# Rework of the second feed-forward's closing stage: the last 128 tokens finished in token-major layout, with matching weight, constant and output layouts

A Trainium2 kernel in Tile, reviewed for correctness before it was run.

## The reference

~~~python
import jax
import jax.numpy as jnp
from jax import lax
import numpy as np
D_MODEL = 1024
BATCH = 1
SEQ = 512
DEPTH = 1
HEAD_DIM = 64
MIX_WIDTH = D_MODEL
NSA_HEADS = MIX_WIDTH // 2 // HEAD_DIM
NSA_KV_HEADS = 2
SWA_HEADS = MIX_WIDTH // 2 // HEAD_DIM
SWA_KV_HEADS = 2
CMP_BLOCK = 32
CMP_STRIDE = 16
CMP_HIDDEN = 256
SEL_BLOCK = 64
SEL_TOPK = 16
SEL_Q_CHUNK = 64
NSA_WINDOW = 512
SWA_WINDOW = 128
BAND_BLOCK = 128
N_NSA_BRANCHES = 3
D_FF = 2816
NORM_EPS = 1e-6
NEG_INF = -1e30
FORCE_SCORE = 1e9
ATTN_SCALE = HEAD_DIM ** -0.5
PROJ_SPLITS = (NSA_HEADS * HEAD_DIM, 2 * N_NSA_BRANCHES * NSA_KV_HEADS * HEAD_DIM, N_NSA_BRANCHES * NSA_HEADS, SWA_HEADS * HEAD_DIM, 2 * SWA_KV_HEADS * HEAD_DIM)
PROJ_WIDTH = sum(PROJ_SPLITS)
kernel_name = "hybrid_nsa_swa_sink_macaron_alibi"
def alibi_slopes(n_heads, n_groups):
    slopes = 2.0 ** (-8.0 * np.arange(1, n_heads + 1) / n_heads)
    return jnp.asarray(slopes.reshape(n_groups, n_heads // n_groups), jnp.float32)
def rmsnorm(x, g):
    xf = x.astype(jnp.float32)
    y = xf * lax.rsqrt(jnp.mean(xf * xf, axis=-1, keepdims=True) + NORM_EPS)
    return (y * g.astype(jnp.float32)).astype(x.dtype)
def swiglu(x, w_in, w_out):
    gate, up = jnp.split(x @ w_in, 2, axis=-1)
    return (jax.nn.silu(gate) * up) @ w_out
def banded_attention(q, k, v, slopes, window, sinks=None):
    B, T, G, R, D = q.shape
    nb = T // BAND_BLOCK
    n_prev = -(-(window - 1) // BAND_BLOCK)
    pad = n_prev * BAND_BLOCK
    kw_len = (n_prev + 1) * BAND_BLOCK
    kp = jnp.pad(k, ((0, 0), (pad, 0), (0, 0), (0, 0))).reshape(B, nb + n_prev, BAND_BLOCK, G, D)
    vp = jnp.pad(v, ((0, 0), (pad, 0), (0, 0), (0, 0))).reshape(B, nb + n_prev, BAND_BLOCK, G, D)
    kw = jnp.concatenate([kp[:, j:j + nb] for j in range(n_prev + 1)], axis=2)
    vw = jnp.concatenate([vp[:, j:j + nb] for j in range(n_prev + 1)], axis=2)
    qb = q.reshape(B, nb, BAND_BLOCK, G, R, D)
    s = jnp.einsum('bnqgrd,bnkgd->bngrqk', qb, kw) * ATTN_SCALE
    t_pos = np.arange(nb)[:, None] * BAND_BLOCK + np.arange(BAND_BLOCK)[None, :]
    s_pos = np.arange(nb)[:, None] * BAND_BLOCK - pad + np.arange(kw_len)[None, :]
    dist = t_pos[:, :, None] - s_pos[:, None, :]
    mask = jnp.asarray((dist >= 0) & (dist < window) & (s_pos[:, None, :] >= 0))
    bias = -slopes[None, :, :, None, None] * jnp.asarray(dist, jnp.float32)[:, None, None]
    s = jnp.where(mask[:, None, None], s + bias, NEG_INF)
    if sinks is not None:
        sink = jnp.broadcast_to(sinks[None, None, :, :, None, None], s.shape[:-1] + (1,))
        p = jax.nn.softmax(jnp.concatenate([s, sink], axis=-1), axis=-1)[..., :-1]
    else:
        p = jax.nn.softmax(s, axis=-1)
    o = jnp.einsum('bngrqk,bnkgd->bnqgrd', p, vw)
    return o.reshape(B, T, G, R, D)
def compress_blocks(kr, pos, w1, b1, w2):
    B, T, G, D = kr.shape
    nc = (T - CMP_BLOCK) // CMP_STRIDE + 1
    idx = np.arange(nc)[:, None] * CMP_STRIDE + np.arange(CMP_BLOCK)[None, :]
    blk = kr[:, idx] + pos[None, None, :, None, :]
    flat = blk.transpose(0, 1, 3, 2, 4).reshape(B, nc, G, CMP_BLOCK * D)
    return jax.nn.gelu(flat @ w1 + b1) @ w2
def selected_attention(q, k, v, sel_idx, slopes):
    B, T, G, R, D = q.shape
    ns = T // SEL_BLOCK
    n_sel = sel_idx.shape[-1]
    nq = T // SEL_Q_CHUNK
    kb = k.reshape(B, ns, SEL_BLOCK, G, D).transpose(0, 3, 1, 2, 4)
    vb = v.reshape(B, ns, SEL_BLOCK, G, D).transpose(0, 3, 1, 2, 4)
    qc = q.reshape(B, nq, SEL_Q_CHUNK, G, R, D).transpose(1, 0, 2, 3, 4, 5)
    ic = sel_idx.reshape(B, nq, SEL_Q_CHUNK, G, n_sel).transpose(1, 0, 2, 3, 4)
    tc = jnp.arange(T).reshape(nq, SEL_Q_CHUNK)
    b_ix = jnp.arange(B)[:, None, None, None]
    g_ix = jnp.arange(G)[None, None, :, None]
    def chunk(args):
        qx, ix, tx = args
        kg = kb[b_ix, g_ix, ix]
        vg = vb[b_ix, g_ix, ix]
        s = jnp.einsum('bcgrd,bcgkld->bcgrkl', qx, kg) * ATTN_SCALE
        spos = ix[..., None] * SEL_BLOCK + jnp.arange(SEL_BLOCK)
        dist = tx[None, :, None, None, None] - spos
        mask = (dist >= 0)[:, :, :, None]
        bias = -slopes[None, None, :, :, None, None] * dist.astype(jnp.float32)[:, :, :, None]
        s = jnp.where(mask, s + bias, NEG_INF)
        C = qx.shape[1]
        p = jax.nn.softmax(s.reshape(B, C, G, R, n_sel * SEL_BLOCK), axis=-1).reshape(s.shape)
        return jnp.einsum('bcgrkl,bcgkld->bcgrd', p, vg)
    o = lax.map(chunk, (qc, ic, tc))
    return o.transpose(1, 0, 2, 3, 4, 5).reshape(B, T, G, R, D)
def nsa_group(q, kc_raw, vc_raw, ks, vs, kw, vw, gate_logits, ck_pos, ck_w1, ck_b1, ck_w2, cv_pos, cv_w1, cv_b1, cv_w2, slopes):
    B, T, G, R, D = q.shape
    kc = compress_blocks(kc_raw, ck_pos, ck_w1, ck_b1, ck_w2).astype(jnp.float32)
    vc = compress_blocks(vc_raw, cv_pos, cv_w1, cv_b1, cv_w2).astype(jnp.float32)
    nc = kc.shape[1]
    blk_end = np.arange(nc) * CMP_STRIDE + CMP_BLOCK - 1
    dist_c = np.arange(T)[:, None] - blk_end[None, :]
    mask_c = jnp.asarray(dist_c >= 0)
    s = jnp.einsum('btgrd,bcgd->bgrtc', q, kc) * ATTN_SCALE
    s = jnp.where(mask_c, s - slopes[:, :, None, None] * jnp.asarray(dist_c, jnp.float32), NEG_INF)
    p_cmp = jnp.where(mask_c, jax.nn.softmax(s, axis=-1), 0.0)
    o_cmp = jnp.einsum('bgrtc,bcgd->btgrd', p_cmp, vc)
    ns = T // SEL_BLOCK
    c_start = np.arange(nc) * CMP_STRIDE
    s_start = np.arange(ns) * SEL_BLOCK
    overlap = np.clip(np.minimum(c_start[:, None] + CMP_BLOCK, s_start[None, :] + SEL_BLOCK) - np.maximum(c_start[:, None], s_start[None, :]), 0, None) / CMP_BLOCK
    p_slc = jnp.einsum('bgrtc,cs->btgs', p_cmp, jnp.asarray(overlap, jnp.float32))
    cur = np.arange(T) // SEL_BLOCK
    blk = np.arange(ns)
    valid = jnp.asarray(blk[None, :] <= cur[:, None])[None, :, None, :]
    forced = jnp.asarray((blk[None, :] == 0) | (blk[None, :] == cur[:, None]) | (blk[None, :] == cur[:, None] - 1))[None, :, None, :]
    score = jnp.where(forced, FORCE_SCORE, jnp.where(valid, p_slc, NEG_INF))
    _, sel_idx = lax.top_k(score, min(SEL_TOPK, ns))
    o_slc = selected_attention(q, ks, vs, sel_idx, slopes)
    o_win = banded_attention(q, kw, vw, slopes, NSA_WINDOW)
    g = jax.nn.sigmoid(gate_logits)
    return g[..., 0:1] * o_cmp + g[..., 1:2] * o_slc + g[..., 2:3] * o_win
def hybrid_mixer(xn, w_in, ck_pos, ck_w1, ck_b1, ck_w2, cv_pos, cv_w1, cv_b1, cv_w2, sinks, w_out):
    B, T, _ = xn.shape
    D = HEAD_DIM
    ga, ra = NSA_KV_HEADS, NSA_HEADS // NSA_KV_HEADS
    gb, rb = SWA_KV_HEADS, SWA_HEADS // SWA_KV_HEADS
    proj = (xn @ w_in).astype(jnp.float32)
    offsets = [int(o) for o in np.cumsum(PROJ_SPLITS)[:-1]]
    q_a, kv_a, gate_a, q_b, kv_b = jnp.split(proj, offsets, axis=-1)
    q_a = q_a.reshape(B, T, ga, ra, D)
    kc_raw, vc_raw, ks, vs, kw, vw = [t.reshape(B, T, ga, D) for t in jnp.split(kv_a, 2 * N_NSA_BRANCHES, axis=-1)]
    gate_a = gate_a.reshape(B, T, ga, ra, N_NSA_BRANCHES)
    o_a = nsa_group(q_a, kc_raw, vc_raw, ks, vs, kw, vw, gate_a, ck_pos, ck_w1, ck_b1, ck_w2, cv_pos, cv_w1, cv_b1, cv_w2, alibi_slopes(NSA_HEADS, NSA_KV_HEADS))
    q_b = q_b.reshape(B, T, gb, rb, D)
    k_b, v_b = [t.reshape(B, T, gb, D) for t in jnp.split(kv_b, 2, axis=-1)]
    o_b = banded_attention(q_b, k_b, v_b, alibi_slopes(SWA_HEADS, SWA_KV_HEADS), SWA_WINDOW, sinks.astype(jnp.float32).reshape(gb, rb))
    o = jnp.concatenate([o_a.reshape(B, T, NSA_HEADS * D), o_b.reshape(B, T, SWA_HEADS * D)], axis=-1)
    return o.astype(xn.dtype) @ w_out
def setup_inputs(seed: int = 0) -> dict:
    key = jax.random.key(seed)
    ks = jax.random.split(key, 24)
    L = DEPTH
    def nrm(k, shape, fan_in):
        return jax.random.normal(k, shape, jnp.float32) * fan_in ** -0.5
    def gain(k, shape):
        return 1.0 + 0.1 * jax.random.normal(k, shape, jnp.float32)
    return {
        'x': jax.random.normal(ks[0], (BATCH, SEQ, D_MODEL), jnp.float32),
        'ffn1_norm': gain(ks[1], (L, D_MODEL)),
        'ffn1_w_in': nrm(ks[2], (L, D_MODEL, 2 * D_FF), D_MODEL),
        'ffn1_w_out': nrm(ks[3], (L, D_FF, D_MODEL), D_FF),
        'mix_norm': gain(ks[4], (L, D_MODEL)),
        'w_mix_in': nrm(ks[5], (L, D_MODEL, PROJ_WIDTH), D_MODEL),
        'cmp_k_pos': 0.5 * jax.random.normal(ks[6], (L, CMP_BLOCK, HEAD_DIM), jnp.float32),
        'cmp_k_w1': nrm(ks[7], (L, CMP_BLOCK * HEAD_DIM, CMP_HIDDEN), CMP_BLOCK * HEAD_DIM),
        'cmp_k_b1': 0.02 * jax.random.normal(ks[8], (L, CMP_HIDDEN), jnp.float32),
        'cmp_k_w2': nrm(ks[9], (L, CMP_HIDDEN, HEAD_DIM), CMP_HIDDEN),
        'cmp_v_pos': 0.5 * jax.random.normal(ks[10], (L, CMP_BLOCK, HEAD_DIM), jnp.float32),
        'cmp_v_w1': nrm(ks[11], (L, CMP_BLOCK * HEAD_DIM, CMP_HIDDEN), CMP_BLOCK * HEAD_DIM),
        'cmp_v_b1': 0.02 * jax.random.normal(ks[12], (L, CMP_HIDDEN), jnp.float32),
        'cmp_v_w2': nrm(ks[13], (L, CMP_HIDDEN, HEAD_DIM), CMP_HIDDEN),
        'swa_sinks': 0.5 * jax.random.normal(ks[14], (L, SWA_HEADS), jnp.float32),
        'w_mix_out': nrm(ks[15], (L, MIX_WIDTH, D_MODEL), MIX_WIDTH),
        'ffn2_norm': gain(ks[16], (L, D_MODEL)),
        'ffn2_w_in': nrm(ks[17], (L, D_MODEL, 2 * D_FF), D_MODEL),
        'ffn2_w_out': nrm(ks[18], (L, D_FF, D_MODEL), D_FF),
        'final_norm': gain(ks[19], (D_MODEL,)),
    }
def reference(x, ffn1_norm, ffn1_w_in, ffn1_w_out, mix_norm, w_mix_in, cmp_k_pos, cmp_k_w1, cmp_k_b1, cmp_k_w2, cmp_v_pos, cmp_v_w1, cmp_v_b1, cmp_v_w2, swa_sinks, w_mix_out, ffn2_norm, ffn2_w_in, ffn2_w_out, final_norm):
    h = x
    for l in range(DEPTH):
        h = h + 0.5 * swiglu(rmsnorm(h, ffn1_norm[l]), ffn1_w_in[l], ffn1_w_out[l])
        h = h + hybrid_mixer(rmsnorm(h, mix_norm[l]), w_mix_in[l], cmp_k_pos[l], cmp_k_w1[l], cmp_k_b1[l], cmp_k_w2[l], cmp_v_pos[l], cmp_v_w1[l], cmp_v_b1[l], cmp_v_w2[l], swa_sinks[l], w_mix_out[l])
        h = h + 0.5 * swiglu(rmsnorm(h, ffn2_norm[l]), ffn2_w_in[l], ffn2_w_out[l])
    return rmsnorm(h, final_norm)
_drawn_inputs = setup_inputs
def setup_inputs(seed=0):
    import zlib
    import numpy as np
    out = dict(_drawn_inputs(seed))
    spreads = {}
    factors = {'cmp_k_pos': 5.06, 'cmp_k_b1': 8.0, 'cmp_v_b1': 8.0, 'swa_sinks': 4.455}
    for name, (base, spread) in spreads.items():
        noise = np.random.default_rng([zlib.crc32(name.encode()), seed]).standard_normal(out[name].shape)
        drawn = base * np.exp(spread * noise) if base else spread * noise
        out[name] = jnp.asarray(drawn.astype(out[name].dtype))
    for name, factor in factors.items():
        out[name] = (out[name] * factor).astype(out[name].dtype)
    return out
~~~

## The kernel before

This version passed the check below.

Parts that the change does not touch are left out, as marked.

~~~python
from contextlib import ExitStack
import numpy as np
import concourse.bass as bass
import concourse.tile as tile
from concourse import mybir
from concourse._compat import with_exitstack
F32 = mybir.dt.float32
F32R = mybir.dt.float32r
BF16 = mybir.dt.bfloat16
AF = mybir.ActivationFunctionType
ALU = mybir.AluOpType
AX = mybir.AxisListType
P = 128
T = 512
D = 1024
KB = D // P
DFF = 2816
FB = DFF // P
HD = 64
NCMP = 31
EPS = 1e-6
NEG = -1e33
NB = {"mm": 4, "sc": 3, "pv": 1}
NU, NT8, NTMP, NRAW = 32, 4, 10, 4
NP1, NP2 = 3, 3
ENDS = [2, 6, 10, 14, 18, 22]
SHARE_S, SHARE_N = 2.0, 0.5
C_ID, C_DIST, C_CMP, C_SWA, C_ROW, C_W = 0, 128, 640, 768, 896, 897
S_G1, S_GM, S_G2, S_GF, S_SINK, S_POS, S_B1, S_W = 0, 8, 16, 24, 32, 40, 72, 76
@with_exitstack
def tile_hybrid(ctx, tc, xT, f1_wi, f1_wo, wm_t, wm_n, cw1, cw2, small, wm_oa, wm_ob, wm_oc, f2_wi, f2_wo, const, out):
    nc = tc.nc
    V, A, PE = nc.vector, nc.scalar, nc.tensor
    sb = ctx.enter_context(tc.tile_pool(name="sb", bufs=1))
    psp = ctx.enter_context(tc.tile_pool(name="psp", bufs=1, space=bass.MemoryType.PSUM))
    def f(ap):
        return ap.bitcast(F32)
    def ps(tag="mm"):
        return psp.tile([P, 512], F32, tag=tag, name=tag, bufs=NB[tag])
    wide_ps = ["mm", "sc", "mm", "sc", "sc"]
    turn = [0]
    def ps_any():
        turn[0] += 1
        return ps(wide_ps[turn[0] % 5])
    def flat(dt=F32R):
        return sb.tile([P, 1024], dt, tag="u", name="u", bufs=NU)
    def unit(dt=F32R):
        return flat(dt).rearrange("p (a t) -> p a t", a=2)
    def double(dt=F32):
        return sb.tile([P, 2112], dt, tag="t8", name="t8", bufs=NT8)
    def tmp():
        return sb.tile([P, 512], F32, tag="tmp", name="tmp", bufs=NTMP)
    h = sb.tile([P, KB, 512], F32, tag="h", name="h")
    sm = sb.tile([P, S_W], F32, tag="sm", name="sm")
    nc.scalar.dma_start(sm, small)
    nc.sync.dma_start(h[:, 0:1, :], xT[:, 0:1, :])
    epsc = sb.tile([P, 1], F32, tag="epsc", name="epsc")
    V.memset(epsc, EPS)
    ones = sb.tile([P, P], F32, tag="ones", name="ones")
    V.memset(ones, 1.0)
    mhalf = sb.tile([P, 4], F32, tag="mhalf", name="mhalf")
    V.memset(mhalf, -0.5)
    wake = ps("pv")
    for _ in range(9):
        PE.matmul(wake[:, :P], ones, ones, start=True, stop=True)
    ident = sb.tile([P, P], F32, tag="ident", name="ident")
    rowm = sb.tile([P, 1], F32, tag="rowm", name="rowm")
# ... lines 68 to 73 left out
    def raw_piece():
        if not half:
            t = double()
            half.extend([t[:, 0:1024], t[:, 1024:2048]])
        return half.pop(0)
    def load_next():
        if stream:
            src, n, whole = stream.pop(0)
            raw = raw_piece()
            nc.sync.dma_start(raw[:, :n], src)
            loaded.append((raw, n, whole))
    def split_next():
        if not loaded:
            load_next()
        if loaded:
# ... lines 89 to 91 left out
            else:
                wh, wl = flat(), flat()
                to_parts(raw, wh, wl, slice(0, n))
                split.append((wh, wl))
            load_next()
    def load_ahead():
        while len(loaded) < NRAW and stream:
            load_next()
    def next_w(ahead=1):
        load_ahead()
        if not split:
            split_next()
        w = split.pop(0)
        while len(split) < ahead and (loaded or stream):
            split_next()
        return w
# ... lines 108 to 122 left out
    def parts(k, gcol, xs):
        gc = sm[:, gcol + k : gcol + k + 1]
        u = unit()
        xs.append(u)
        A.activation(u[:, 0, :], h[:, k, :], AF.Copy, scale=gc)
        V.scalar_tensor_tensor(u[:, 1, :], h[:, k, :], gc, f(u[:, 0, :]), op0=ALU.mult, op1=ALU.subtract)
    def squares(k, acc, zero=0.0):
        if k == 0:
            A.activation(acc, h[:, k, :], AF.Square, bias=zero)
        else:
            sq = tmp()
            A.activation(sq, h[:, k, :], AF.Square, bias=zero)
            V.tensor_tensor(acc, acc, sq, op=ALU.add)
    def feed(k, gcol, xs, acc):
        parts(k, gcol, xs)
        squares(k, acc)
    def new_acc():
        return sb.tile([P, 512], F32, tag="acc", name="acc", bufs=1)
    def rstd_col(acc):
        pc = ps("pv")
        for t in range(4):
            PE.matmul(pc[:, t : t + 1], acc[:, t * P : (t + 1) * P], ones[:, 0:1], start=True, stop=True)
        rc = sb.tile([P, 4], F32, tag="rc", name="rc", bufs=2)
        A.activation(rc, pc[:, 0:4], AF.Identity, scale=1.0 / D, bias=epsc[:, 0:1])
        rcol = sb.tile([P, 4], F32, tag="rcol", name="rcol", bufs=2)
        nc.gpsimd.tensor_tensor(rcol, rc, mhalf, op=ALU.pow)
        return rcol
    def rstd_bc(rcol):
# ... lines 151 to 155 left out
        bc = sb.tile([P, 512], F32, tag="bc", name="bc", bufs=1)
        A.copy(bc, pb)
        return bc
    def mm3_steps(o, wh, wl, ks, xs, first, last):
        for q, k in ks:
            c = slice(q * P, (q + 1) * P)
# ... lines 162 to 166 left out
            yield 0.65
    def run(gen):
        for _ in gen:
            pass
# ... lines 171 to 173 left out
    ALLK = [(k, k) for k in range(KB)]
# ... lines 175 to 240 left out
    def sums_of_w(raws, wi, j, WF):
# ... lines 242 to 255 left out
        WF[j, "B11"] = b11[:, 0, :], b11[:, 1, :]
        wh, wl = flat(), flat()
        A.copy(wh, t[:, 0:1024])
        yield
        V.tensor_tensor(t[:, 1536:2048], r[:, 1536:2048], t[:, 512:1024], op=ALU.subtract)
        V.tensor_tensor(wl, t[:, 0:1024], f(wh), op=ALU.subtract)
        halves("T1", "T2", wh, wl)
        wh, wl = flat(), flat()
        A.copy(wh, r[:, 1024:2048])
        yield
        V.tensor_tensor(wl, r[:, 1024:2048], f(wh), op=ALU.subtract)
        halves("B22", "B21", wh, wl)
        wh, wl = flat(), flat()
        A.copy(wh, t[:, 1024:2048])
        yield
        V.tensor_tensor(wl, t[:, 1024:2048], f(wh), op=ALU.subtract)
        halves("T3", "T4", wh, wl)
        if j + 2 < FB:
            raws[j + 2] = load_raw(wi, j + 2)
        yield
    def product(o, w, x, first):
        for k in range(4):
            c = slice(k * P, (k + 1) * P)
            new = first and k == 0
            PE.matmul(o, w[0][:, c], x[k], start=new, stop=False, skip_group_check=not first)
            PE.matmul(o[:, :256], w[1][:, c], x[k][:, 0], start=False, stop=k == 3, skip_group_check=not first)
    def ffn(xs, acc, wi, wo, plain, gnext):
        gcol = S_G1 if gnext is not None else S_G2
        bc = rcol = None
        gs, held = {}, []
        XF = {n: [] for n in ("A11", "A12", "A22", ("S", 1), ("S", 2), ("S", 3), ("S", 4))}
        WF = {}
# ... lines 288 to 291 left out
        def put_g(j, gg):
            u = unit()
            gs[j] = u
            A.copy(u[:, 0, :], gg)
            yield
            V.tensor_tensor(u[:, 1, :], gg, f(u[:, 0, :]), op=ALU.subtract)
            yield
        def gated(j, pg, pu):
            z = tmp()
            V.tensor_tensor(z, pg, bc, op=ALU.mult)
            sg = tmp()
            A.activation(sg, z, AF.Silu)
            yield
            zu = tmp()
            V.tensor_tensor(zu, pu, bc, op=ALU.mult)
            yield
            V.tensor_tensor(zu, zu, sg, op=ALU.mult)
            yield from put_g(j, zu)
        oraw, opiece = [], []
        def out_load():
            if oraw_todo:
                i, j0, j1 = oraw_todo.pop(0)
                raw = tmp()
                nc.sync.dma_start(raw[:, : (j1 - j0) * P], wo[i, :, j0 * P : j1 * P])
                oraw.append((raw, (j1 - j0) * P))
        def out_split():
            if not oraw:
                out_load()
            if oraw:
# ... lines 321 to 325 left out
                out_load()
        starts = [0] + ENDS[:-1]
        oraw_todo = [(i, a, b) for a, b in zip(starts, ENDS) for i in range(KB)]
        def out_w():
            while len(oraw) < 2 and oraw_todo:
                out_load()
            if not opiece:
                out_split()
            w = opiece.pop(0)
            out_split()
            return w
        def out_steps(g):
            j0, j1 = starts[g], ENDS[g]
            def seed(i):
                A.activation(obanks[i % 2], h[:, i, :], AF.Copy, scale=2.0)
            if g == 0:
                seed(0)
            for i in range(KB):
                wh, wl = out_w()
                o = obanks[i % 2]
                if i + 1 < KB:
                    seed(i + 1)
                for q in range(j1 - j0):
                    c = slice(q * P, (q + 1) * P)
                    u = gs[j0 + q]
                    PE.matmul(o, wh[:, c], u[:, 0, :], start=False, stop=False, skip_group_check=True)
                    PE.matmul(o, wh[:, c], u[:, 1, :], start=False, stop=False, skip_group_check=True)
                    PE.matmul(o, wl[:, c], u[:, 0, :], start=False, stop=q == j1 - j0 - 1, skip_group_check=True)
                    yield 0.65
                A.activation(h[:, i, :], o, AF.Copy, scale=0.5)
                if i == KB - 1 and g < len(ENDS) - 2:
                    seed(0)
        def out_next():
            j0, j1 = starts[-1], ENDS[-1]
            for i in range(KB):
                wh, wl = out_w()
                o = ps_any()
                run(mm3_steps(o, wh, wl, [(q, j0 + q) for q in range(j1 - j0)], gs, True, True))
                V.scalar_tensor_tensor(h[:, i, :], o, 0.5, h[:, i, :], op0=ALU.mult, op1=ALU.add)
                feed(i, gnext, nxs, nacc)
                if i == KB // 2:
                    split_next()
        def out_last():
            j0, j1 = starts[-1], ENDS[-1]
            ta, tb = slice(0, 256), slice(256, 512)
            ws = []
            open_ = []
            for n in range(4):
                o = ps("pv" if n == 3 else "sc")
                PE.matmul(o, gs[j0][:, 0, :P], gs[j0][:, 0, :], start=True, stop=True)
                open_.append(o)
            def products(o, i, ts, first):
                wh, wl = ws[i]
                qs = range(j1 - j0)
                for q in qs:
                    c = slice(q * P, (q + 1) * P)
                    u = gs[j0 + q]
                    n, e = first and q == 0, q == qs[-1]
                    PE.matmul(o, wh[:, c], u[:, 0, ts], start=n, stop=False, skip_group_check=not first)
                    PE.matmul(o, wh[:, c], u[:, 1, ts], start=False, stop=False, skip_group_check=not first)
                    PE.matmul(o, wl[:, c], u[:, 0, ts], start=False, stop=e, skip_group_check=not first)
            def add(i, ts, sq):
                if 0 < i < KB - 1:
                    V.tensor_tensor(nacc[:, ts], nacc[:, ts], sq, op=ALU.add)
            for i in range(KB):
                ws.append(out_w())
                o = ps()[:, ta]
                products(o, i, ta, True)
                V.scalar_tensor_tensor(h[:, i, ta], o, 0.5, h[:, i, ta], op0=ALU.mult, op1=ALU.add)
                sq = nacc[:, ta] if i == 0 else tmp()[:, ta]
                A.activation(sq, h[:, i, ta], AF.Square)
                add(i, ta, sq)
                A.activation(h[:, i, ta], h[:, i, ta], AF.Copy, scale=sm[:, S_GF + i : S_GF + i + 1])
                if i % 2 == 1:
                    A.activation(
                        open_[i // 2].rearrange("p (a t) -> p a t", a=2), h[:, i - 1 : i + 1, tb], AF.Copy, scale=2.0
                    )
            half_g = sb.tile([P, KB], F32, tag="half_g", name="half_g")
            V.tensor_scalar(half_g, sm[:, S_GF : S_GF + KB], 0.5, None, op0=ALU.mult)
            norm = last_norm(0, nacc, sq)
            os_ = [open_[i // 2][:, i % 2 * 256 : i % 2 * 256 + 256] for i in range(KB)]
            for n, i in enumerate((0, 2, 4, 6, 1, 3, 5, 7)):
                products(os_[i], i, tb, False)
                sq = nacc[:, tb] if n == 0 else tmp()[:, ta]
                A.activation(sq, os_[i], AF.Square, scale=0.5)
                add(n, tb, sq)
                A.activation(h[:, i, tb], os_[i], AF.Copy, scale=half_g[:, i : i + 1])
                next(norm, None)
            run(last_norm(256, nacc, sq))
        def out_advance(d):
            owed[0] += d
            while owed[0] > 0 and outs:
                t = next(outs[0], None)
                if t is None:
                    outs.pop(0)
                else:
                    owed[0] -= t
            if not outs:
                owed[0] = 0.0
        def side_step(n=1):
            for _ in range(n):
                while side and next(side[0], side) is side:
                    side.pop(0)
        todo = state["squares"]
        early = bool(todo)
        rc_at, bc_at = ((2, 6), (3, 4)) if early else ((0, 3), (1, 1))
        side.append(sums_of_x(xs, gcol, XF))
        done, later = [], []
        def between(n, k):
            nonlocal bc, rcol
            if (n, k) == rc_at:
                rcol = rstd_col(acc)
                if not early:
                    A.activation(late, acc[:, 0:1], AF.Silu)
            elif (n, k) == bc_at:
                bc = rstd_bc(rcol)
# ... lines 442 to 444 left out
        for n in range(2 * plain):
            if early and n < 2:
                if n == 0:
                    two = [(split.pop(0), ps_any()) for _ in range(2)]
                    steps = [mm3_steps(o, wh, wl, ALLK, xs, True, True) for (wh, wl), o in two]
                    for m in (3, 2, 3):
                        for g in steps:
                            for _ in range(m):
                                next(g)
                    for g in steps:
                        run(g)
                    split_next()
                    while todo:
# ... lines 458 to 460 left out
            else:
                wh, wl = next_w(2)
                o = ps_any()
                for k, _ in enumerate(mm3_steps(o, wh, wl, ALLK, xs, True, True)):
                    between(n, k)
                done.append(o)
# ... lines 467 to 472 left out
            if n % 2 == 1:
                held.append((n // 2, *done[-2:]))
            while bc is not None and held:
                fin = gated(*held.pop(0))
                if early and n == 2 * plain - 1:
                    later.append(fin)
                else:
                    run(fin)
        side_step(20)
        obanks = [ps("sc"), ps("pv")]
        for o in obanks:
            PE.matmul(o, xs[0][:, 0, :P], xs[0][:, 0, :], start=True, stop=True)
        outs.append(out_steps(0))
        t1, t2 = slice(0, 256), slice(256, 512)
        banks = [ps() for _ in range(2)]
        for o in banks:
            PE.matmul(o, xs[0][:, 0, :P], xs[0][:, 0, :], start=True, stop=True)
        live = {}
        def joined(z, o):
            A.copy(z, o[:, t2])
            V.tensor_tensor(z, o[:, t1], z, op=ALU.add)
        def piece_of(j, p):
            if p == 1:
                live[j] = ps("sc"), banks[j % 2], None, None, None
                b1, b2 = live[j][:2]
                product(b1, WF.pop((j, "B11")), XF["A11"], True)
                A.copy(b2, b1)
                return
            b1, b2, b3, su, z = live[j]
            if p == 5:
                b3, su, z = ps(), tmp(), tmp()
                live[j] = b1, b2, b3, su, z
                product(b3, WF.pop((j, "T1")), XF["S", 1], True)
                A.copy(su, b3)
            elif p == 6:
                product(b2, WF.pop((j, "T2")), XF["S", 2], False)
                V.tensor_tensor(b3, b2, su, op=ALU.add)
            elif p == 2:
                product(b1, WF.pop((j, "B21")), XF["A12"], False)
# ... lines 512 to 514 left out
            elif p == 7:
                product(b2, WF.pop((j, "T3")), XF["S", 3], False)
                V.tensor_tensor(su, b2, su, op=ALU.add)
                w = tmp()
                joined(w[:, t1], b3)
                V.tensor_tensor(w[:, t2], su[:, t1], su[:, t2], op=ALU.add)
                V.tensor_tensor(w, w, bc, op=ALU.mult)
                live[j] = b1, b2, b3, w, z
            elif p == 4:
                product(b2, WF.pop((j, "T4")), XF["A22"], False)
                joined(z[:, t2], b2)
                V.tensor_tensor(z, z, bc, op=ALU.mult)
                A.activation(z, z, AF.Silu)
                del live[j]
                later.append(finish(j, su, z))
        def finish(j, su, z):
            V.tensor_tensor(su, su, z, op=ALU.mult)
            yield from put_g(j, su)
        order = []
        for j in range(plain, FB):
            order += [(j, 1)] + ([(j - 1, 4)] if j > plain else []) + [(j, p) for p in (5, 6, 2, 3, 7)]
        order.append((FB - 1, 4))
        nacc = new_acc()
        for n, (j, p) in enumerate(order):
            if p == 1 and j + 1 < FB:
                side.append(sums_of_w(raws, wi, j + 1, WF))
            piece_of(j, p)
            while later and next(later[0], later) is later:
                later.pop(0)
            side_step()
            if p == 6 and j in ENDS:
                outs.append(out_steps(ENDS.index(j)))
            out_advance(0.7 if j >= ENDS[-2] else 0.6 if j < ENDS[1] else 1.0)
            if j >= FB - 1 and not side and len(opiece) < 4:
                out_split()
        if gnext is not None:
            use_mixer()
            use_plain(f2_wi, NP2)
            load_ahead()
        for fin in later:
            run(fin)
        for g in outs:
            run(g)
        if gnext is None:
            out_last()
        else:
            out_next()
        return nxs, nacc
    def last_norm(t0, sacc, sq):
        ts = slice(t0, t0 + 256)
        pc = ps()
        for n in range(2):
            PE.matmul(pc[:, n : n + 1], sacc[:, t0 + n * P : t0 + (n + 1) * P], ones[:, 0:1], start=True, stop=False)
            PE.matmul(pc[:, n : n + 1], sq[:, n * P : (n + 1) * P], ones[:, 0:1], start=False, stop=True)
        rc = sb.tile([P, 2], F32, tag="rcl", name="rcl", bufs=2)
        A.activation(rc, pc[:, 0:2], AF.Sqrt, scale=1.0 / D, bias=epsc[:, 0:1])
        V.reciprocal(rc, rc)
        yield
        pb = ps()[:, :256]
        for n in range(2):
            PE.matmul(
                pb[:, n * P : (n + 1) * P], rc[:, n : n + 1].to_broadcast([P, P]), ident, start=True, stop=True
            )
        for k0 in range(0, KB, 2):
            y = tmp().rearrange("p (b t) -> p b t", b=2)
            for k in range(k0, k0 + 2):
                V.tensor_tensor(y[:, k - k0, :], h[:, k, ts], pb, op=ALU.mult)
            nc.sync.dma_start(out[:, k0 : k0 + 2, ts], y)
            yield
    acc = new_acc()
    xs = []
    first = []
    for _ in range(2):
        src, _n, _whole = stream.pop(0)
        raw, wh, wl = raw_piece(), flat(), flat()
        first.append((src, raw, wh, wl))
        split.append((wh, wl))
    def x_in(k, n):
        nc.sync.dma_start(h[:, k : k + n, :], xT[:, k : k + n, :])
    def w_in(j, c):
        nc.sync.dma_start(first[j][1][:, c], first[j][0][:, c])
    def w_parts(j, c):
        to_parts(*first[j][1:], c)
    ca, cb = slice(0, 512), slice(512, 1024)
    nc.scalar.dma_start(first[0][1][:, ca], first[0][0][:, ca])
    late = sb.tile([P, 1], F32, tag="late", name="late")
    A.activation(late, epsc, AF.Silu)
    x_in(1, 2)
    w_in(1, slice(0, 1024))
    x_in(3, 2)
    w_in(0, cb)
    x_in(5, 2)
    x_in(7, 1)
    nc.sync.dma_start(ident, const[:, C_ID : C_ID + P])
    parts(0, S_G1, xs)
    w_parts(0, ca)
    parts(1, S_G1, xs)
    parts(2, S_G1, xs)
    w_parts(1, ca)
    parts(3, S_G1, xs)
    parts(4, S_G1, xs)
    w_parts(0, cb)
    w_parts(1, cb)
    for k in range(5, KB):
        parts(k, S_G1, xs)
    A.activation(late, f(xs[KB - 1][:, 0, 0:1]), AF.Copy, scale=0.0)
    state["squares"] = [(k, acc, late) for k in range(KB)]
    xs, acc = ffn(xs, acc, f1_wi, f1_wo, NP1, S_GM)
    cst = flat(F32)[:, :C_W]
    nc.sync.dma_start(cst, const)
    V.tensor_copy(rowm, cst[:, C_ROW : C_ROW + 1])
    idb = sb.tile([P, P], BF16, tag="idb", name="idb")
    V.tensor_copy(idb, ident)
    swm = sb.tile([P, P], BF16, tag="swm", name="swm")
    V.tensor_copy(swm, cst[:, C_SWA : C_SWA + P])
    tabs, tabs2 = flat(), flat(F32)
    dist = tabs[:, :512]
    V.tensor_copy(dist, cst[:, C_DIST : C_DIST + 512])
    diag = sb.tile([P, P], BF16, tag="diag", name="diag")
    V.tensor_copy(diag, cst[:, C_DIST + 384 : C_DIST + 512])
    dch = sb.tile([P, P], BF16, tag="dch", name="dch")
    V.tensor_copy(dch, cst[:, C_CMP : C_CMP + P])
    dcl = sb.tile([P, P], BF16, tag="dcl", name="dcl")
    V.tensor_tensor(dcl, cst[:, C_CMP : C_CMP + P], dch, op=ALU.subtract)
    def slopes(g):
        if state["slopes"][0] == g:
            return state["slopes"][1]
        a = tabs[:, 512:1024].rearrange("p (r k) -> p r k", r=4)
        b = tabs2[:, 0:256].bitcast(BF16).rearrange("p (r k) -> p r k", r=4)
        for r in range(4):
            V.tensor_scalar(a[:, r, :], ident, 2.0 ** -(g * 4 + r + 1), None, op0=ALU.mult)
            V.tensor_scalar(b[:, r, :], ident, 2.0 ** -(g * 4 + r + 1), None, op0=ALU.mult)
        state["slopes"] = g, (a, b)
        return a, b
    state["slopes"] = None, None
    state["cmp"] = 0
    slopes(1)
    nsink = sb.tile([P, 8], F32, tag="nsink", name="nsink")
    V.tensor_scalar(nsink, sm[:, S_SINK : S_SINK + 8], -1.0, None, op0=ALU.mult)
    lo, hi = slice(0, HD), slice(HD, P)
    def proj(b, o):
        wh, wl = next_w()
        yield from mm3_steps(o, wh, wl, ALLK, xs, True, True)
    CV = sb.tile([P, 2, 2, HD], F32R, tag="cv", name="cv")
    ct = unit()
    zero = ones.unsqueeze(1).to_broadcast([P, 4, P])
    A.activation(CV.rearrange("p g a d -> p (g a d)").rearrange("p (a t) -> p a t", t=P), zero[:, :2], AF.Copy, scale=0.0)
    for a in range(2):
        A.activation(ct[:, a, :].rearrange("p (a t) -> p a t", t=P), zero, AF.Copy, scale=0.0)
    def compressed(kv):
        o = ps()
        yield from proj(kv, o)
        kr = tmp().rearrange("p (g s) -> p g s", g=2)
        for g in range(2):
            rows = slice(g * HD, (g + 1) * HD)
            for par in range(2):
                V.tensor_tensor(
                    kr[par * HD : (par + 1) * HD, g, :],
                    o[rows, :].rearrange("p (s two) -> p two s", two=2)[:, par, :],
                    state["bc"][rows, :].rearrange("p (s two) -> p two s", two=2)[:, par, :],
                    op=ALU.mult,
                )
        fr = unit(F32)
        for mh in range(2):
            c = S_POS + kv * 16 + mh * 8
            V.tensor_tensor(
                fr[:, mh, :].rearrange("p (b m) -> p b m", m=8),
                kr.rearrange("p g (b m) -> p (g b) m", m=8),
                sm[:, c : c + 8].unsqueeze(1).to_broadcast([P, 64, 8]),
                op=ALU.add,
            )
        state["win", kv] = fr
    def network(kv):
        frv = state["win", kv].rearrange("p a (g s) -> p a g s", g=2)
        o = ps()
        w2 = tmp()[:, :P]
        nc.sync.dma_start(w2, cw2[kv])
        hT = tabs2[:, 512 + 124 * kv : 636 + 124 * kv].rearrange("p (c n) -> p c n", c=2)
        for c in range(2):
            oc = o[:, c * 64 : c * 64 + 62]
            for mh in range(2):
                w = next_w()
                for mm in range(8):
# ... lines 698 to 701 left out
                    if mm % 4 == 3:
                        yield 0.86
            b1 = sm[:, S_B1 + kv * 2 + c : S_B1 + kv * 2 + c + 1]
            V.tensor_scalar(hT[:, c, :], oc, b1, None, op0=ALU.add)
        x = hT.rearrange("p c n -> p (c n)")
        y = tmp()[:, :124]
        V.tensor_tensor(y, x, x, op=ALU.mult)
        V.tensor_scalar(y, y, 0.044715, 1.0, op0=ALU.mult, op1=ALU.add)
        V.tensor_tensor(y, y, x, op=ALU.mult)
        V.tensor_scalar(y, y, -50.0, None, op0=ALU.max)
        A.activation(y, y, AF.Exp, scale=-2.0 * (2.0 / np.pi) ** 0.5)
        V.tensor_scalar(y, y, 1.0, None, op0=ALU.add)
        V.reciprocal(y, y)
        V.tensor_tensor(x, x, y, op=ALU.mult)
        state["hT", kv] = hT, w2.rearrange("p (c d) -> p c d", c=2)
    def network_o(kv):
        hT, w2 = state["hT", kv]
        po = ps()
        if kv == 0:
            for c in range(2):
                PE.matmul(po[:HD, :62], w2[:, c, :], hT[:, c, :], start=c == 0, stop=c == 1)
            kc = tmp()
            V.memset(kc[:HD, :64], 0.0)
            V.tensor_copy(
# ... lines 726 to 730 left out
        else:
            vc = tmp()
            V.memset(vc[:32, :128], 0.0)
            for g in range(2):
# ... lines 735 to 744 left out
    KT = []
    SK = []
# ... lines 747 to 771 left out
    VT = []
    ge = sb.tile([P, 4, 24], F32, tag="ge", name="ge")
# ... lines 774 to 801 left out
    Q = {}
# ... lines 803 to 813 left out
    OB = [None] * 8
# ... lines 815 to 818 left out
    def small_t(n, name):
        return sb.tile([P, n], F32, tag="st" + name, name=name, bufs=3)
    def transposed(pl, rows, cols):
# ... lines 822 to 827 left out
        return u
    def put_o(pv, kb0, i):
        low = tmp()
        A.copy(low[lo, :], pv[hi, :])
# ... lines 832 to 837 left out
        for a in range(2):
# ... lines 839 to 842 left out
            V.tensor_tensor(u[:, 1, ts], ob[:, a, :], f(u[:, 0, ts]), op=ALU.subtract)
    def times_values(work, pv, first, last):
        ahead = None
        for n in range(len(work) + 1):
# ... lines 847 to 861 left out
    class Nsa:
        def __init__(self, g, i, br):
            self.g, self.i, self.br = g, i, br
        def scores(self):
            g, i, br = self.g, self.i, self.br
            W = P * (i + 1)
# ... lines 868 to 877 left out
            def soft(o, j, p):
                V.tensor_reduce(nm[:, j : j + 1], o, axis=AX.X, op=ALU.max, negate=True)
                A.activation(p, o, AF.Exp, bias=nm[:, j : j + 1], accum_out=su[:, j : j + 1])
            def bias(o):
                if i == 0:
                    PE.matmul(o, sidb[:, r, :], diag, start=False, stop=True)
# ... lines 884 to 1039 left out
    def advance():
        while fillers:
            name, gen, needs = fillers[0]
            if not all(n in done for n in needs):
                return None
            d = next(gen, None)
            if d is not None:
                return d
            done.add(name)
            fillers.pop(0)
        return None
    def attend(stages):
        owed = [0.0]
        def step(gen, share):
            d = next(gen, None)
            if d is None:
                return False
# ... lines 1057 to 1065 left out
        for s in stages + [None]:
            if s is not None:
                while not all(n in done for n in s.needs):
                    assert advance() is not None or all(n in done for n in s.needs)
            sc = s.scores() if s is not None else iter(())
            ou = prev.outputs() if prev is not None else iter(())
            share = (s or prev).share
            for _ in range(3):
                step(sc, share)
            a = b = True
            while a or b:
                b = step(ou, share)
                a = step(sc, share)
            if prev is not None:
                done.add(prev.name)
            prev = s
    kb, vals = keys(8, "b"), values()
    for _ in ALLK:
        next(kb)
    state["rcol"] = rstd_col(acc)
    for _ in range(8):
        next(vals)
    state["bc"] = rstd_bc(state["rcol"])
    run(kb)
    run(vals)
    run(queries(11))
    run(queries(12))
    piece("q9", queries(9))
    piece("q10", queries(10))
# ... lines 1095 to 1108 left out
    nxs = []
    nacc = new_acc()
    stages = []
    for g in (1, 0):
# ... lines 1113 to 1122 left out
    attend(stages)
    while advance() is not None:
        pass
    run(mix_out((2, 3), True))
    ffn(nxs, nacc, f2_wi, f2_wo, NP2, None)
def _consts():
    c = np.zeros((P, C_W), np.float32)
    c[:, C_ID : C_ID + P] = np.eye(P)
    q = np.arange(P)[:, None]
    d = np.arange(512)[None, :] - 384 - q
    c[:, C_DIST : C_DIST + 512] = np.where(d <= 0, d, NEG)
    for i in range(4):
        dc = 16 * np.arange(32)[None, :] + 31 - (128 * i + q)
        ok = (dc <= 0) & (np.arange(32)[None, :] < NCMP)
        c[:, C_CMP + 32 * i : C_CMP + 32 * i + 32] = np.where(ok, dc, NEG)
    c[:, C_SWA : C_SWA + P] = np.where(np.arange(P)[None, :] > q, 0.0, NEG)
    c[:, C_ROW] = (np.arange(P) >= 31).astype(np.float32)
    return c
def _layout(inp):
    a = {k: np.asarray(v) for k, v in inp.items()}
    con = np.ascontiguousarray
    def kxp(w):
        k = w.shape[0] // P
        return w.reshape(k, P, -1)
    r = {}
    r["xT"] = con(a["x"][0].T.reshape(KB, P, T).transpose(1, 0, 2))
    for n, p, plain in (("f1", "ffn1", NP1), ("f2", "ffn2", NP2)):
        w = a[p + "_w_in"][0].reshape(KB, P, 2, FB, P).transpose(3, 2, 1, 0, 4)
        q = w.reshape(FB, 2, P, 2, 512)
        q = np.stack([q[:, 0, :, 0], q[:, 1, :, 0], q[:, 1, :, 1], q[:, 0, :, 1]], axis=2).reshape(FB, P, 2, 1024)
        r[n + "_wi"] = con(np.concatenate([w[:plain].reshape(plain, 2, P, 1024), q[plain:].transpose(0, 2, 1, 3)]))
        w = a[p + "_w_out"][0].reshape(FB, P, KB, P)
        r[n + "_wo"] = con(w.transpose(2, 1, 0, 3).reshape(KB, P, FB * P))
    w = a["w_mix_in"][0]
    starts = [512, 640, 768, 1024, 0, 128, 256, 384, 1816, 1304, 1432, 1560, 1688]
    r["wm_t"] = con(np.stack([kxp(w[:, s : s + P]).transpose(1, 0, 2).reshape(P, KB * P) for s in starts]))
    gate = w[:, 1280:1304].reshape(D, 2, 4, 3)[:, :, :, [1, 2, 0]].transpose(0, 1, 3, 2).reshape(D, 24)
    n = np.concatenate([w[:, 896:1024], w[:, 1152:1280], w[:, 1944:2072], gate], axis=1)
    r["wm_n"] = con(n.reshape(4, 2, P, 408).transpose(0, 2, 1, 3).reshape(4, P, 816))
    w1 = np.stack([a["cmp_k_w1"][0], a["cmp_v_w1"][0]])
    r["cw1"] = con(w1.reshape(2, 2, 8, P, 2, P).transpose(0, 4, 1, 3, 2, 5).reshape(2, 4, P, 1024))
    w2 = np.stack([a["cmp_k_w2"][0], a["cmp_v_w2"][0]])
    r["cw2"] = con(w2.reshape(2, 2, P, HD).transpose(0, 2, 1, 3).reshape(2, P, P))
    s = np.zeros((P, S_W), np.float32)
    for c, n in ((S_G1, "ffn1_norm"), (S_GM, "mix_norm"), (S_G2, "ffn2_norm"), (S_GF, "final_norm")):
        s[:, c : c + KB] = a[n].reshape(KB, P).T
    s[:, S_SINK : S_SINK + 8] = a["swa_sinks"][0][None, :]
    for kv, n in enumerate(("cmp_k_pos", "cmp_v_pos")):
        p = a[n][0].reshape(16, 2, HD).transpose(1, 2, 0).reshape(P, 16)
        s[:, S_POS + 16 * kv : S_POS + 16 * kv + 16] = p
    for kv, n in enumerate(("cmp_k_b1", "cmp_v_b1")):
        s[:, S_B1 + 2 * kv : S_B1 + 2 * kv + 2] = a[n][0].reshape(2, P).T
    r["small"] = s
    w = a["w_mix_out"][0].reshape(KB, P, KB, P)
    for n, kbs in (("wm_oa", (4, 5, 6, 7)), ("wm_ob", (0, 1)), ("wm_oc", (2, 3))):
        per = KB // len(kbs)
        v = w[list(kbs)].reshape(len(kbs), P, KB // per, per, P)
        r[n] = con(v.transpose(2, 1, 3, 0, 4).reshape(KB // per, P, KB * P))
    r["const"] = _consts()
    return r
def _unpack(o):
    return o.transpose(2, 1, 0).reshape(T, D)
OUT_SHAPE = (P, KB, T)
_ORDER = ["xT", "f1_wi", "f1_wo", "wm_t", "wm_n", "cw1", "cw2", "small", "wm_oa", "wm_ob", "wm_oc", "f2_wi", "f2_wo", "const"]
def kernel(**inputs):
    import concourse.bacc as _bacc
    from concourse.bass_utils import run_bass_kernel_spmd as _run
    lay = _layout(inputs)
    nc = _bacc.Bacc("TRN2", target_bir_lowering=False, num_devices=1)
    arrays, args = {}, []
    for name in _ORDER:
        arr = lay[name]
        arrays[f"in_{name}_dram"] = arr
        args.append(
            nc.dram_tensor(f"in_{name}_dram", arr.shape, mybir.dt.from_np(arr.dtype), kind="ExternalInput").ap()
        )
    args.append(nc.dram_tensor("out_0_dram", (P, KB, T), F32, kind="ExternalOutput").ap())
    with tile.TileContext(nc) as tc:
        tile_hybrid(tc, *args)
    r = _run(nc, [arrays], core_ids=[0])
    o = np.asarray(r.results[0]["out_0_dram"])
    return np.ascontiguousarray(_unpack(o))[None]
~~~

## The change

The last output group of the second feed-forward now treats the first 384 tokens and the last 128 tokens differently. The first 384 stay channel-major and go through `last_norm`. The last 128 are transposed into two PSUM banks that hold the residual, and the down-projection accumulates onto them with tokens as the stationary operand, so the RMS sum becomes a free-axis accumulation. This shortens the tail: the 384-token norm and its stores overlap the token-major matmuls, and the final 128 tokens need neither a partition reduction nor a broadcast matmul. The host layout repacks the last group of `f2_wo`, appends the broadcast final gain to `const`, and unpacks the token-major part of the output.

~~~diff
--- before.py
+++ after.py
@@ -25,8 +25,9 @@
 NP1, NP2 = 3, 3
 ENDS = [2, 6, 10, 14, 18, 22]
 SHARE_S, SHARE_N = 2.0, 0.5
 C_ID, C_DIST, C_CMP, C_SWA, C_ROW, C_W = 0, 128, 640, 768, 896, 897
+C_ALL = C_W + D
 S_G1, S_GM, S_G2, S_GF, S_SINK, S_POS, S_B1, S_W = 0, 8, 16, 24, 32, 40, 72, 76
 @with_exitstack
 def tile_hybrid(ctx, tc, xT, f1_wi, f1_wo, wm_t, wm_n, cw1, cw2, small, wm_oa, wm_ob, wm_oc, f2_wi, f2_wo, const, out):
     nc = tc.nc
@@ -366,53 +367,64 @@
                 if i == KB // 2:
                     split_next()
         def out_last():
             j0, j1 = starts[-1], ENDS[-1]
-            ta, tb = slice(0, 256), slice(256, 512)
+            n_j = j1 - j0
+            ta, tb = slice(0, 384), slice(384, 512)
+            gb = flat(F32)
+            nc.sync.dma_start(gb, const[:, C_W:])
+            gh = flat().rearrange("p (q a t) -> p q a t", q=n_j, a=2)
+            for q in range(n_j):
+                A.activation(gh[:, q], f(gs[j0 + q][:, :, tb]), AF.Copy, scale=0.5)
+            turned = [ps("sc") for _ in range(2)]
+            for e in range(2):
+                for k in range(4):
+                    PE.matmul(
+                        turned[e][:, k * P : (k + 1) * P], h[:, 4 * e + k, tb], ident,
+                        start=k == 0, stop=k == 0, is_transpose=True, skip_group_check=k > 0,
+                    )
             ws = []
-            open_ = []
-            for n in range(4):
-                o = ps("pv" if n == 3 else "sc")
-                PE.matmul(o, gs[j0][:, 0, :P], gs[j0][:, 0, :], start=True, stop=True)
-                open_.append(o)
-            def products(o, i, ts, first):
-                wh, wl = ws[i]
-                qs = range(j1 - j0)
-                for q in qs:
-                    c = slice(q * P, (q + 1) * P)
+            for i in range(KB):
+                if i % 4 == 0:
+                    ws.append([out_w() for _ in range(n_j)])
+                o = ps()[:, ta]
+                c = slice(i % 4 * P, (i % 4 + 1) * P)
+                for q in range(n_j):
+                    wh, wl = ws[-1][q]
                     u = gs[j0 + q]
-                    n, e = first and q == 0, q == qs[-1]
-                    PE.matmul(o, wh[:, c], u[:, 0, ts], start=n, stop=False, skip_group_check=not first)
-                    PE.matmul(o, wh[:, c], u[:, 1, ts], start=False, stop=False, skip_group_check=not first)
-                    PE.matmul(o, wl[:, c], u[:, 0, ts], start=False, stop=e, skip_group_check=not first)
-            def add(i, ts, sq):
-                if 0 < i < KB - 1:
-                    V.tensor_tensor(nacc[:, ts], nacc[:, ts], sq, op=ALU.add)
-            for i in range(KB):
-                ws.append(out_w())
-                o = ps()[:, ta]
-                products(o, i, ta, True)
+                    PE.matmul(o, wh[:, c], u[:, 0, ta], start=q == 0, stop=False)
+                    PE.matmul(o, wh[:, c], u[:, 1, ta], start=False, stop=False)
+                    PE.matmul(o, wl[:, c], u[:, 0, ta], start=False, stop=q == n_j - 1)
                 V.scalar_tensor_tensor(h[:, i, ta], o, 0.5, h[:, i, ta], op0=ALU.mult, op1=ALU.add)
                 sq = nacc[:, ta] if i == 0 else tmp()[:, ta]
                 A.activation(sq, h[:, i, ta], AF.Square)
-                add(i, ta, sq)
+                if 0 < i < KB - 1:
+                    V.tensor_tensor(nacc[:, ta], nacc[:, ta], sq, op=ALU.add)
                 A.activation(h[:, i, ta], h[:, i, ta], AF.Copy, scale=sm[:, S_GF + i : S_GF + i + 1])
-                if i % 2 == 1:
-                    A.activation(
-                        open_[i // 2].rearrange("p (a t) -> p a t", a=2), h[:, i - 1 : i + 1, tb], AF.Copy, scale=2.0
-                    )
-            half_g = sb.tile([P, KB], F32, tag="half_g", name="half_g")
-            V.tensor_scalar(half_g, sm[:, S_GF : S_GF + KB], 0.5, None, op0=ALU.mult)
-            norm = last_norm(0, nacc, sq)
-            os_ = [open_[i // 2][:, i % 2 * 256 : i % 2 * 256 + 256] for i in range(KB)]
-            for n, i in enumerate((0, 2, 4, 6, 1, 3, 5, 7)):
-                products(os_[i], i, tb, False)
-                sq = nacc[:, tb] if n == 0 else tmp()[:, ta]
-                A.activation(sq, os_[i], AF.Square, scale=0.5)
-                add(n, tb, sq)
-                A.activation(h[:, i, tb], os_[i], AF.Copy, scale=half_g[:, i : i + 1])
-                next(norm, None)
-            run(last_norm(256, nacc, sq))
+            norm = last_norm(nacc, sq)
+            su = sb.tile([P, 2], F32, tag="rcs", name="rcs")
+            ys = [tmp(), tmp()]
+            for e in range(2):
+                o = turned[e]
+                for q in range(n_j):
+                    wh, wl = ws[e][q]
+                    PE.matmul(o, gh[:, q, 0, :], wh, start=False, stop=False, skip_group_check=True)
+                    PE.matmul(o, gh[:, q, 1, :], wh, start=False, stop=False, skip_group_check=True)
+                    PE.matmul(o, gh[:, q, 0, :], wl, start=False, stop=q == n_j - 1, skip_group_check=True)
+                    if 4 * e + q >= 2:
+                        next(norm, None)
+                A.activation(tmp(), o, AF.Square, accum_out=su[:, e : e + 1])
+                if e == 0:
+                    next(norm, None)
+                    V.tensor_tensor(ys[0], o, gb[:, 0:512], op=ALU.mult)
+            V.tensor_tensor(su[:, 0:1], su[:, 0:1], su[:, 1:2], op=ALU.add)
+            A.activation(su[:, 0:1], su[:, 0:1], AF.Sqrt, scale=1.0 / D, bias=epsc[:, 0:1])
+            V.reciprocal(su[:, 0:1], su[:, 0:1])
+            A.activation(ys[0], ys[0], AF.Copy, scale=su[:, 0:1])
+            V.scalar_tensor_tensor(ys[1], turned[1], su[:, 0:1], gb[:, 512:], op0=ALU.mult, op1=ALU.mult)
+            for e, queue in enumerate((nc.scalar, nc.sync)):
+                queue.dma_start(out[:, 4 * e : 4 * e + 4, tb], ys[e].rearrange("p (k c) -> p k c", k=4))
+            run(norm)
         def out_advance(d):
             owed[0] += d
             while owed[0] > 0 and outs:
                 t = next(outs[0], None)
@@ -559,28 +571,28 @@
             out_last()
         else:
             out_next()
         return nxs, nacc
-    def last_norm(t0, sacc, sq):
-        ts = slice(t0, t0 + 256)
+    def last_norm(sacc, sq):
         pc = ps()
-        for n in range(2):
-            PE.matmul(pc[:, n : n + 1], sacc[:, t0 + n * P : t0 + (n + 1) * P], ones[:, 0:1], start=True, stop=False)
-            PE.matmul(pc[:, n : n + 1], sq[:, n * P : (n + 1) * P], ones[:, 0:1], start=False, stop=True)
-        rc = sb.tile([P, 2], F32, tag="rcl", name="rcl", bufs=2)
-        A.activation(rc, pc[:, 0:2], AF.Sqrt, scale=1.0 / D, bias=epsc[:, 0:1])
+        for n in range(3):
+            c = slice(n * P, (n + 1) * P)
+            PE.matmul(pc[:, n : n + 1], sacc[:, c], ones[:, 0:1], start=True, stop=False)
+            PE.matmul(pc[:, n : n + 1], sq[:, c], ones[:, 0:1], start=False, stop=True)
+        rc = sb.tile([P, 3], F32, tag="rcl", name="rcl")
+        A.activation(rc, pc[:, 0:3], AF.Sqrt, scale=1.0 / D, bias=epsc[:, 0:1])
         V.reciprocal(rc, rc)
         yield
-        pb = ps()[:, :256]
-        for n in range(2):
+        yield
+        pb = ps()[:, :384]
+        for n in range(3):
             PE.matmul(
                 pb[:, n * P : (n + 1) * P], rc[:, n : n + 1].to_broadcast([P, P]), ident, start=True, stop=True
             )
-        for k0 in range(0, KB, 2):
-            y = tmp().rearrange("p (b t) -> p b t", b=2)
-            for k in range(k0, k0 + 2):
-                V.tensor_tensor(y[:, k - k0, :], h[:, k, ts], pb, op=ALU.mult)
-            nc.sync.dma_start(out[:, k0 : k0 + 2, ts], y)
+        for k in range(KB):
+            y = tmp()[:, :384]
+            V.tensor_tensor(y, h[:, k, 0:384], pb, op=ALU.mult)
+            nc.sync.dma_start(out[:, k, 0:384], y)
             yield
     acc = new_acc()
     xs = []
     first = []
@@ -595,9 +607,9 @@
         nc.sync.dma_start(first[j][1][:, c], first[j][0][:, c])
     def w_parts(j, c):
         to_parts(*first[j][1:], c)
     ca, cb = slice(0, 512), slice(512, 1024)
-    nc.scalar.dma_start(first[0][1][:, ca], first[0][0][:, ca])
+    w_in(0, ca)
     late = sb.tile([P, 1], F32, tag="late", name="late")
     A.activation(late, epsc, AF.Silu)
     x_in(1, 2)
     w_in(1, slice(0, 1024))
@@ -620,9 +632,9 @@
     A.activation(late, f(xs[KB - 1][:, 0, 0:1]), AF.Copy, scale=0.0)
     state["squares"] = [(k, acc, late) for k in range(KB)]
     xs, acc = ffn(xs, acc, f1_wi, f1_wo, NP1, S_GM)
     cst = flat(F32)[:, :C_W]
-    nc.sync.dma_start(cst, const)
+    nc.sync.dma_start(cst, const[:, :C_W])
     V.tensor_copy(rowm, cst[:, C_ROW : C_ROW + 1])
     idb = sb.tile([P, P], BF16, tag="idb", name="idb")
     V.tensor_copy(idb, ident)
     swm = sb.tile([P, P], BF16, tag="swm", name="swm")
@@ -1151,9 +1163,13 @@
         q = w.reshape(FB, 2, P, 2, 512)
         q = np.stack([q[:, 0, :, 0], q[:, 1, :, 0], q[:, 1, :, 1], q[:, 0, :, 1]], axis=2).reshape(FB, P, 2, 1024)
         r[n + "_wi"] = con(np.concatenate([w[:plain].reshape(plain, 2, P, 1024), q[plain:].transpose(0, 2, 1, 3)]))
         w = a[p + "_w_out"][0].reshape(FB, P, KB, P)
-        r[n + "_wo"] = con(w.transpose(2, 1, 0, 3).reshape(KB, P, FB * P))
+        w = con(w.transpose(2, 1, 0, 3).reshape(KB, P, FB * P))
+        if n == "f2":
+            c = ENDS[-2] * P
+            w[:, :, c:] = a[p + "_w_out"][0][c:].reshape(4, P, 2, 512).transpose(2, 0, 1, 3).reshape(KB, P, 512)
+        r[n + "_wo"] = w
     w = a["w_mix_in"][0]
     starts = [512, 640, 768, 1024, 0, 128, 256, 384, 1816, 1304, 1432, 1560, 1688]
     r["wm_t"] = con(np.stack([kxp(w[:, s : s + P]).transpose(1, 0, 2).reshape(P, KB * P) for s in starts]))
     gate = w[:, 1280:1304].reshape(D, 2, 4, 3)[:, :, :, [1, 2, 0]].transpose(0, 1, 3, 2).reshape(D, 24)
@@ -1177,12 +1193,13 @@
     for n, kbs in (("wm_oa", (4, 5, 6, 7)), ("wm_ob", (0, 1)), ("wm_oc", (2, 3))):
         per = KB // len(kbs)
         v = w[list(kbs)].reshape(len(kbs), P, KB // per, per, P)
         r[n] = con(v.transpose(2, 1, 3, 0, 4).reshape(KB // per, P, KB * P))
-    r["const"] = _consts()
+    r["const"] = np.concatenate([_consts(), np.broadcast_to(a["final_norm"].reshape(1, D), (P, D))], axis=1)
     return r
 def _unpack(o):
-    return o.transpose(2, 1, 0).reshape(T, D)
+    a = o[:, :, : T - P].transpose(2, 1, 0).reshape(T - P, D)
+    return np.concatenate([a, o[:, :, T - P :].reshape(P, D)])
 OUT_SHAPE = (P, KB, T)
 _ORDER = ["xT", "f1_wi", "f1_wo", "wm_t", "wm_n", "cw1", "cw2", "small", "wm_oa", "wm_ob", "wm_oc", "f2_wi", "f2_wo", "const"]
 def kernel(**inputs):
     import concourse.bacc as _bacc
~~~

## The check

The check is the build for the chip, then a run in the instruction-level simulator with its race detector on. The run must end, and the outputs must be finite and agree with the reference within bounds. The ways it can end:

A. it passes
B. a data race: two accesses to the same memory (SBUF, PSUM or DRAM) that nothing orders, a PSUM bank conflict among them
C. a semaphore race: a wait that different increments can meet, or an increment or clear that is not ordered with a wait and can change what the wait sees
D. deadlock or hang: instructions wait on each other for ever, whether the build finds the cycle, the simulator stops, or the run times out
E. NaN or inf turns up in an output or on the way
F. wrong values: finite, but they differ from the reference by more than the check allows
G. a read of memory that was never written or still holds another tile's data, or an access out of bounds
H. the build refuses the kernel: no space, an operand or instruction that the hardware rules do not allow, or a check of the builder such as low-precision accumulation
I. the chip stops the program with an error

## The review, before the run

**PSUM seeding of `turned` (least trusted).** Each of the two "sc" banks receives four fp32 transposes with `start=k == 0`, then 12 F32R matmuls with `start=False`.
- The k=0 transpose clears the whole bank's written bits and sets columns 0–127. Transposes k=1..3 find clear bits, overwrite, and set their own columns.
- The products then add over all 512 columns. Had every transpose used `start=True`, only the last block would have survived.
- This relies on fp32 transposes setting the bits. The Trainium skill's "PSUM — Partial Sum Buffer" page says they do, unlike 1- and 2-byte ones. If the simulator treated them alike, the residual would be lost and the values wrong.
- Order holds: `h[:, i, :]` is finished in order of i, all writers are on PE, and accesses to one bank of one tile are kept in traced order.
- Operands fit: `h` is stationary and `ident` moving, both F32, into F32 PSUM.

**Arithmetic.** `turned` holds h.T unscaled and `gh` is 0.5·g. The factor is a power of two, so the F32R high and low parts stay exact. The sum is h + 0.5·g·W, matching the channel-major `0.5` step. All three split products are present.

**Weight layout.** c = 18·128 = 2304, leaving 512 rows. Piece 4e+q holds rows q·128+p and channels e·512 to e·512+511.
- `out_w` pops in order, so `ws[e][q]` is that piece.
- In the channel-major loop, `i % 4 * P` within `ws[i // 4]` selects channels i·128.
- Groups 0–4 read columns below 2304, which are unchanged, and f1 is untouched. The reshape copies, so the assignment is to writable memory.

**Norm of 384 tokens.** `nacc[:, ta]` holds i=0..6 and `sq` holds i=7. `last_norm` reads only three 128-column slices, all written. The unwritten columns 384–511 of `nacc` are never read.

**Generator trips.** `next(norm)` runs at (e=0, q=2), (0,3), after the e=0 square, and at four q of e=1.
- The two bare yields consume the first two calls.
- The third builds `pb` and emits k=0, and the next four emit k=1..4.
- `run(norm)` emits k=5..7, so all eight rows are stored.

**Slots.**
- "u": 4 live `gs` + 8 weight pieces + `gb` + `gh` = 14 of 32. The old version also held all 8 pieces, and nothing earlier waits on `gb` or `gh`.
- "sc": two of three, while `obanks[0]` may hold the third until group 4 ends.
- "mm": one `o` per i, then `pc` and `pb`, within four.
- "tmp": `sq`, two `ys`, square dumps and `y` tiles turn over within ten. `ys[0]` is held until `su` is ready, but the `y` tiles do not depend on it.
- "rcl" and "rcs" are each allocated once.

**Cross-engine PSUM access.** ScalarE squares `turned[0]` and VectorE multiplies the same bank into `ys[0]`, with no data dependency between the two. Such reads collide on the chip. Tile's bank tracker serialises a same-bank pair of two engines within a tile, so this should be ordered. On `turned[1]` the VectorE read depends on `su`, which depends on the ScalarE read.

**RMS of the last tokens.** `accum_out=su[:, e : e + 1]` sums 512 channels per token. The halves are added, then scaled by 1/D with eps, square-rooted and inverted. `soft` already uses `accum_out` this way. `gb` is indexed by channel along the free axis, which matches the token-major tiles.

**Operand rules.** `scalar_tensor_tensor` takes one PSUM and one SBUF tensor. The F32R moving width is 384 or 512. `gh[:, q]` and its source are both [P, 2, 128].

**Output.** Tiles go to `out[:, 4e:4e+4, 384:]`, and `_unpack` reshapes [token, block, channel] to D. The other stores cover 0:384, so the regions are disjoint and complete.

**Const.** Width is 897+1024. The `cst` load is cut to `[:, :C_W]`, `gb` reads the rest, and the dtype stays float32. Moving the first weight load to the sync queue only changes the issuing queue.

Chances: A 0.76, B 0.05, C 0.01, D 0.03, E 0.01, F 0.07, G 0.02, H 0.04, I 0.01.
Forecast: A.

## The result

The version passed the check. It also gave the right result on a Trainium2 chip.

## Why

**The residual seed in `turned`.** The four transposes into each bank use `start=k == 0`, so the bank's written bits are cleared once. The transposes for k=1..3 find clear bits, overwrite their own 128 columns and set those bits.

The 12 products per bank all use `start=False` and span 512 columns, so they add onto the transposed residual. With `start=True` on every transpose, the last one would have cleared the bits of columns 0–383. The first product would then have overwritten the residual there, giving finite wrong values.

The step also needs fp32 transposes to set the bits. The Trainium skill's page "PSUM — Partial Sum Buffer" says they do, while 1- and 2-byte ones do not. A residual lost over 128 tokens could hardly have agreed with the reference, so the pass speaks for this on the simulator and on the chip.

**Scale.** The old code seeded with 2h and scaled by 0.5 on the way out. The new code seeds with h and puts the half into `gh` through `AF.Copy, scale=0.5`. Halving a normal number changes its exponent and not its significand, so both split parts stay exact. Dropping the 0.5 would have doubled the feed-forward term for the last 128 tokens.

**Weight pieces.** `n_j` is 22 − 18 = 4, so two groups of four pieces use up the eight that `out_w` delivers. `reshape(4, P, 2, 512).transpose(2, 0, 1, 3)` makes piece 4e+q hold row block q and channel half e.

The channel-major loop takes `i % 4 * P` inside `ws[-1]`, and the token-major loop takes the whole of `ws[e][q]`. Both match that layout. The `if n == "f2"` guard matters: `out_next` in the first feed-forward still reads pieces indexed by output block.

**`last_norm` spread over the products.** The condition `4 * e + q >= 2` holds for two trips at e=0 and four at e=1. With the call after the first square that makes seven steps. Two reach the bare yields and five emit k=0..4. `run(norm)` emits k=5..7; without it three of the eight `out[:, k, 0:384]` blocks would have stayed unwritten.

Its matmuls go to "mm" banks, so their `start=True` cannot clear bits in the open "sc" banks. In `pc`, each column's pair is finished before the next column's `start=True`.

**Partial accumulator.** In `out_last`, `nacc` is now written only in columns 0–383. `last_norm` reads `n * P` for n = 0..2, which stops at 384. A fourth column of `sacc`, 384–511, holds bytes that this tile never wrote.

**Two readers of one bank.** ScalarE squares `turned[0]` and VectorE multiplies it by `gb` with no data dependency between them. Tile orders two engines' accesses to the same PSUM bank within one tile. On `turned[1]` the VectorE read also waits for `su`, which the ScalarE read produces.

**Slots.** `ys[0]` keeps one of ten "tmp" slots until its store is done, and that store waits for `su`. The `y` tiles of k=0..4 and the square dumps turn over without needing it: a `y` tile waits for its store, and the square dump has no later reader. "sc" needs two of three slots, and `obanks[0]` finishes in code order before `out_last` begins.

**Output.** The stores cover `0:384` and `tb`, which are disjoint and complete. `_unpack` reads the last 128 columns as token, block, channel, as `ys[e].rearrange("p (k c) -> p k c", k=4)` wrote them.

**Not settled.** No run left a part out, so each named slip is not run. The lines of `out_split` are left out, so its exact slot use is inferred from the earlier version, which also held eight pieces. No timing is shown.

## On a chip

The check counts a PSUM bank conflict as a data race, so the simulator pass already speaks for the order of the ScalarE and VectorE reads of one bank. That order matters because the Trainium skill's page "PSUM — Partial Sum Buffer" says the chip does not arbitrate and colliding readers mostly get wrong data. Here the stated result adds a right answer on a Trainium2 chip. That covers the inputs and timing of that run, and nothing shown says how often it was repeated.

## The review in hindsight

The forecast was right. The deciding step was the trace of the written bits: "The k=0 transpose clears the whole bank's written bits", the later transposes overwrite and set, "The products then add over all 512 columns". It took the rule from the documented behaviour of fp32 transposes and from the `start=k == 0` argument, which is where the change could most easily have gone wrong.

The trip count of `next(norm)` and the piece index 4e+q were worked out with numbers, and both hold.

One phrase is loose. "Order holds: `h[:, i, :]` is finished in order of i, all writers are on PE" mixes two buffers. The writers of `turned` are on PE, but the `tb` columns of `h` are last written in `out_steps` by `A.activation(h[:, i, :], o, AF.Copy, scale=0.5)` on ScalarE. The order from that write to the transposes comes from Tile's dependency on `h`. The conclusion is unaffected.

## What to carry to other kernels

When several TensorE writes to the same partitions and to different columns seed one PSUM bank before an accumulation, check that only the first one issued there carries the start flag, that each seed sets the written bits for its element size, and that every later product goes without the flag. When a layout changes for one stage only, follow the host packing, each device index and the host unpacking with real numbers, and check that other users of the same array keep the old layout. When a generator is stepped between other work, count its yields against the calls and look for the drain at the end.
